# A change to a kernel

A Trainium2 kernel in raw Bass. Each change is traced through the code before it is run; then its result is given, and at the end why.

## The inputs

From the reference program:

~~~python
D_MODEL = 1024
BATCH = 1
SEQ = 256
DEPTH = 1
N_META = 16
EPS = 1e-6
BLOCK = 128
D_RNN = D_MODEL
RG_BLOCKS = 8
RG_BS = D_RNN // RG_BLOCKS
CONV_W = 4
RG_C = 8.0
MLA_HEADS = 16
Q_LORA = 384
KV_LORA = 256
QK_NOPE = 64
QK_ROPE = 32
V_DIM = 64
ROPE_BASE = 10000.0
PEER_HEADS = 8
PEER_NKEYS = 128
PEER_EXPERTS = PEER_NKEYS * PEER_NKEYS
PEER_QDIM = 256
PEER_TOPK = 16
IN_SIZES = (D_RNN, D_RNN, Q_LORA, KV_LORA, QK_ROPE, D_MODEL, D_MODEL)
IN_SPLITS = tuple(int(s) for s in np.cumsum(IN_SIZES)[:-1])
D_IN = int(sum(IN_SIZES))
DEPTH_2 = 2
N_A_LAYERS = DEPTH_2 // 2
N_B_LAYERS = DEPTH_2 - N_A_LAYERS
HEAD_DIM = 64
SB_HEADS = D_MODEL // HEAD_DIM
SWA_Q_HEADS = D_MODEL // HEAD_DIM
SWA_KV_HEADS = 4
SWA_GROUP = SWA_Q_HEADS // SWA_KV_HEADS
WINDOW = 128
Q_BLOCK = 128
D_FF = 2816
ROPE_THETA = 10000.0
RMS_EPS = 1e-6
FFN_RES_SCALE = 0.5
_drawn_inputs = setup_inputs
def setup_inputs(seed=0):
    out = dict(first_inputs(seed))
    for name, value in second_inputs(seed + 1).items():
        if name != "x":
            out[name + "_2"] = value
    return out
def setup_inputs(seed=0):
    import zlib
    import numpy as np
    out = dict(_drawn_inputs(seed))
    spreads = {}
    factors = {'norm1_g': 3.878,
     'rg_ba': 8.0,
     'rg_bx': 7.241,
     'q_norm_g': 7.607,
     'kv_norm_g': 7.747,
     'final_g': 4.714,
     'ffn1_norm_2': 4.788,
     'mix_norm_2': 3.901,
     'ffn2_norm_2': 5.967,
     'kv_norm_2': 8.0,
     'swa_sinks_2': 53.056,
     'final_norm_2': 8.289}
    for name, (base, spread) in spreads.items():
        noise = np.random.default_rng([zlib.crc32(name.encode()), seed]).standard_normal(out[name].shape)
        drawn = base * np.exp(spread * noise) if base else spread * noise
        out[name] = __import__('jax').numpy.asarray(drawn.astype(out[name].dtype))
    for name, factor in factors.items():
        out[name] = (out[name] * factor).astype(out[name].dtype)
    return out
~~~

## The kernel

This version passes the check below. Parts that the changes do not touch are left out, as marked.

~~~python
import numpy as np
import concourse.bass as bass
from concourse import mybir
from contextlib import ExitStack
F32 = mybir.dt.float32
F32R = mybir.dt.float32r
U32 = mybir.dt.uint32
ALU = mybir.AluOpType
ACT = mybir.ActivationFunctionType
AX = mybir.AxisListType
P = 128
D = 1024
C = D // P
S = 256
META = 16
T = S + META
TP = 384
EPS = 1e-6
QL, KVL = 384, 256
H, NOPE, ROPE, VD = 16, 64, 32, 64
FF = 2816
NF = FF // P
FH = NF // 2
PH, NKEY, TOPK = 8, 128, 16
TAB = 1281
RAW = 4
TILE = P * 16
# ... lines 28 to 31 left out
def ring_order():
# ... lines 33 to 41 left out
    first, width, pair, res, count, order, part, pairs_of = {}, {}, {}, {}, {}, [], {}, {}
    for name, blocks, cols, pairs in stages:
        first[name], width[name], pair[name], res[name], count[name] = b, cols, r, n, blocks
        order.append(name)
        part[name], pairs_of[name] = m, pairs
# ... lines 47 to 50 left out
    return first, width, pair, res, count, order, part, pairs_of
FIRST, WIDTH, PAIR, RES, BLOCKS, ORDER, PART, PAIRS_OF = ring_order()
END = FIRST[ORDER[-1]] + BLOCKS[ORDER[-1]]
NORMS = [("n1", C), ("cq", QL // P), ("ckv", KVL // P), ("n2", C), ("final1", 0), ("f0", C), ("mix0", C),
         ("f1", C), ("kv", C), ("f2", C), ("mix1", C), ("f3", C), ("final2", 0)]
# ... lines 56 to 61 stand in the diff
        ("mix1", C), ("kv", C), ("final2", C)]
NV = sum(n for _, n in VECS)
class Chain:
    def __init__(self, eng, sem):
        self.eng, self.sem, self.n, self.off = eng, sem, 0, 0
    def link(self, ins):
        self.n += 1
        ins.then_inc(self.sem, 1)
        self.eng.wait_ge(self.sem, self.n + self.off)
# ... lines 71 to 78 left out
def program(nc, w, out, stop):
    ctx = ExitStack()
    with ctx:
        def sb(name, cols, dt=F32):
            return ctx.enter_context(nc.sbuf_tensor(name, [P, cols], dt))
        def sem(name):
            return ctx.enter_context(nc.semaphore(name))
# ... lines 86 to 89 left out
        op_hi, op_lo = sb("op_hi", 24 * S, F32R), sb("op_lo", 24 * S, F32R)
        h_all = sb("h_all", C * T)
        arena = sb("arena", 11520)
        half = sb("half", C * S)
        tmp = sb("tmp", 1088)
        acc = [sb(f"acc{i}", T) for i in range(2)]
        tables = sb("tables", TAB + 4 * P)
        keys = sb("keys", 2 * NKEY)
        small = sb("small", TOPK + H)
        picks = sb("picks", 4 * 2 * TOPK)
        vecs = sb("vecs", NV)
        lam_t = sb("lam_t", 8 * C)
        soft = sb("soft", 24 + 1 + H)
        eps = sb("eps", 1)
        bank = [ctx.enter_context(nc.psum_tensor(f"bank{i}", [P, 512], F32)) for i in range(8)]
        def chunks(t, n, width, at=0):
            return t[:, at:at + n * width].rearrange("p (c t) -> p c t", t=width)
        h_t = chunks(h_all, C, T)
        hs = h_t[:, :, META:T]
        xf = [tmp[:, 0:T], tmp[:, T:2 * T]]
        sg = [tmp[:, 544:800], tmp[:, 800:1056]]
        xn = (chunks(xn_hi, C, T), chunks(xn_lo, C, T))
# ... lines 112 to 121 left out
        xc = chunks(arena, C, T, 2200)
# ... lines 123 to 136 left out
        ones, ident, tri, swap = (tables[:, TAB + P * i:TAB + P * (i + 1)] for i in range(4))
        sb_mask, swa_mask = tables[:, 0:384], tables[:, 384:769]
        cos2, sin2 = tables[:, 769:769 + S], tables[:, 769 + S:TAB]
        pulled = [arena[:, 2 * D * n:2 * D * (n + 1)] for n in range(4)]
        x_tok = chunks(arena, 2, D, 8 * D)
        x_f = chunks(half, C, S)
        q_s = [half[:, 512 * n:512 * (n + 1)] for n in range(2)]
        q_at = [pulled[3][:, 0:512], q_s[1]] + [q_s[n % 2] for n in range(2, PH)]
        product = half[:, D:2 * D]
        scratch = arena[:, 10 * D:11520]
        diag = [tmp[:, P * n:P * (n + 1)] for n in range(2)]
        y_tok = chunks(arena, 2, D)
# ... lines 149 to 154 stand in the diff
        az, sp_t, wt = ([arena[:, 7680 + 768 * a + 384 * n:8064 + 768 * a + 384 * n] for n in range(2)] for a in range(3))
        four = (bank[4], bank[5], bank[2], bank[3])
        o2 = y_rnn
        k_sh, v_sh, k_raw = chunks(arena, 2, S), chunks(arena, 2, S, 512), chunks(arena, 2, S, 1024)
        q_sw, q_half = chunks(arena, C, S, 2048), chunks(arena, C, S, 4096)
        sw_p = [arena[:, 6144 + 386 * n:6530 + 386 * n] for n in range(4)]
        sw_pt = [arena[:, 7688 + 384 * n:8072 + 384 * n] for n in range(2)]
        V_AT, at = {}, 0
        for name, n in VECS:
            V_AT[name] = (at, n)
# ... lines 165 to 168 left out
        cl, ncl = lam_t[:, 0:C], lam_t[:, C:2 * C]
        names, at = {}, 0
        for name, n in (("s", NKEY), ("cand", 256), ("left", 256), ("hit", 256), ("t1", 16), ("t2", 16), ("i1", 16),
                        ("i2", 16), ("f1", 16), ("f2", 16), ("best", 16), ("at", 16), ("hi", 16), ("lo", 16),
                        ("fh", 16), ("fl", 16), ("e1", 16), ("e2", 16), ("neg", 1), ("sum", 1), ("rs", 1)):
# ... lines 174 to 179 left out
        hi_done, lo_done = sem("hi_done"), sem("lo_done")
        even_done, odd_done = sem("even_done"), sem("odd_done")
        act_read, dve_read = sem("act_read"), sem("dve_read")
# ... lines 183 to 192 stand in the diff
        lru_act, lru_dve, lru_pool = sem("lru_act"), sem("lru_dve"), sem("lru_pool")
        y_f, y_hi, y_lo = sem("y_f"), sem("y_hi"), sem("y_lo")
        kr_in, kr_ready = sem("kr_in"), sem("kr_ready")
# ... lines 196 to 208 left out
        peer_h, h_scaled = sem("peer_h"), sem("h_scaled")
        gate_in, up_in = sem("gate_in"), sem("up_in")
        in_hi, in_lo = sem("in_hi"), sem("in_lo")
# ... lines 212 to 221 left out
        def each(eng, n, body, tail=0, per=RAW, peel=False):
            first = min(RAW, n - tail) if peel else 0
            for k in range(first):
                body(k, 0)
            turns = (n - tail - first) // per
            if turns >= 2:
                with eng.Fori(0, turns) as i:
                    for u in range(first, first + per):
                        body(u, i * (per // RAW) if per > RAW else i)
            else:
                turns = 0
            for k in range(first + per * turns, n):
                body(k, 0)
        block = ctx.enter_context(nc.Block())
# ... lines 236 to 246 stand in the diff
                    b = FIRST[name] + k
                    if b >= RAW:
                        sp.wait_ge(lo_done, b - RAW + 1 + 4 * i)
                    at = src[bass.ds(k + 4 * i, 1), :, :] if not isinstance(i, int) else src[k:k + 1, :, :]
                    sp.dma_start(raw[b % RAW][:, 0:cols], at.rearrange("a p n -> (a p) n"))\
                      .then_inc(landed[b % RAW], 16)
# ... lines 253 to 258 stand in the diff
            sp.wait_ge(*((h_scaled, C) if stop == "pq" else (h_scaled, 2 * C) if stop == ORDER[-1] else (h_new, RES[stop] + C)))
            sp.dma_start(out, hs).then_inc(stored, 16)
            sp.wait_ge(stored, 16)
        @block.gpsimd
        def _(pool):
            pool.memset(eps[:, :], EPS).then_inc(pads, 1)
            pool.memset(xrp[:, :, 0:3], 0.0).then_inc(pads, 1)
            for part in ckvn:
                pool.memset(part[:, :, T:TP].bitcast(F32), 0.0).then_inc(pads, 1)
            pool.wait_ge(lru_act, 1)
            nc.gpsimd.tensor_tensor(i_t[:, :, :], i_t[:, :, :], xc[:, :, :], ALU.mult).then_inc(lru_pool, 1)
            pool.wait_ge(lru_pool, 1)
# ... lines 271 to 277 stand in the diff
                    q = TOPK * n + s
                    if q >= 4:
                        pool.wait_ge(row_used, q - 3)
# ... lines 281 to 285 left out
        def _(pe):
            def mm3(o, wt, x, first=True, last=True):
# ... lines 288 to 298 left out
            def odd_free(r, i=0):
                if r >= 2:
                    pe.wait_ge(dve_read, r - 1 + 4 * i)
            def pair_stage(name, x, n=T, norm=None, after=None):
                def body(k, i):
                    b, r = FIRST[name] + k, PAIR[name] + k
                    split_ready(name, k, i)
                    for c, free, done in ((0, even_free, even_done), (1, odd_free, odd_done)):
                        free(r, i)
# ... lines 308 to 325 stand in the diff
                nc.tensor.matmul(o[:, 0:n], ones, a[:, 0:n], start=True, stop=True).then_inc(ss_done, 1)
            def residual_stage(name, x, ready):
                def body(k, i):
                    b = FIRST[name] + k
                    split_ready(name, k, i)
                    for c in range(2):
# ... lines 332 to 334 left out
                        for kk in range(C):
                            if k == 0 and c == 0:
                                pe.wait_ge(*ready(kk))
                            last = mm3(bank[4 + n % 2][:, 0:S], tiles(b, C * c + kk), (x[0][:, kk, :], x[1][:, kk, :]),
# ... lines 339 to 347 stand in the diff
                pe.wait_ge(conv_lo, c + 1)
                x = conv[0][:, c, :], conv[1][:, c, :]
                even_free(r)
# ... lines 351 to 353 left out
            pair_stage("lat", xn)
            pair_stage("gr", xs, n=S, after=lambda k: (norm_sum("cq", S), norm_sum("ckv", T)) if k == 1 else None)
            for k in range(4):
                split_ready("uq", k, 0)
                for c in range(4):
                    r = PAIR["uq"] + 2 * k + c // 2
                    (odd_free if c % 2 else even_free)(r)
                    for kk in range(3):
                        if k == 0 and c == 0:
                            pe.wait_ge(xlo_done, SPLIT0["cq"] + kk + 1)
                        last = mm3(bank[2 * (r % 2) + c % 2][:, 0:S], tiles(FIRST["uq"] + k, 3 * c + kk),
                                   (cqn[0][:, kk, :], cqn[1][:, kk, :]), kk == 0, kk == 2)
                    last.then_inc(odd_done if c % 2 else even_done, 1)
            split_ready("uk", 0, 0)
            for c in range(C):
                r = PAIR["uk"] + c // 2
                (odd_free if c % 2 else even_free)(r)
                for kk in range(2):
                    if c == 0:
                        pe.wait_ge(xlo_done, SPLIT0["ckv"] + kk + 1)
                    last = mm3(bank[2 * (r % 2) + c % 2][:, 0:T], tiles(FIRST["uk"], 2 * c + kk),
                               (ckvn[0][:, kk, 0:T], ckvn[1][:, kk, 0:T]), kk == 0, kk == 1)
                last.then_inc(odd_done if c % 2 else even_done, 1)
            split_ready("uv", 0, 0)
            wv = chunks(w_hi[FIRST["uv"] % 2], 2, D), chunks(w_lo[FIRST["uv"] % 2], 2, D)
            for t in range(3):
                r = PAIR["uv"] + t
                for hf, free, done in ((0, even_free, even_done), (1, odd_free, odd_done)):
                    free(r)
                    for kk in range(2):
                        last = mm3(bank[2 * (r % 2) + hf][:, :],
# ... lines 385 to 387 left out
                    last.then_inc(done, 1)
# ... lines 389 to 430 left out
            def mix(k, i):
# ... lines 432 to 434 left out
                for kk in range(C):
                    last = mm3(bank[2 * (r % 2)][:, 0:S], tiles(b, kk), (xs[0][:, kk, :], xs[1][:, kk, :]),
# ... lines 437 to 440 left out
                for kk in range(C):
                    if k == 0 and kk == 0:
                        pe.wait_ge(y_lo, 1)
                    last = mm3(bank[2 * (r % 2) + 1][:, 0:S], tiles(b, C + kk), (y[0][:, kk, :], y[1][:, kk, :]),
# ... lines 445 to 450 left out
            def token_major():
                for t in range(2):
                    for c in range(C):
                        last = nc.tensor.transpose(bank[4 + 2 * t + c // 4][:, P * (c % 4):P * (c % 4 + 1)],
                                                   x_f[:, c, P * t:P * t + P], ident)
                    last.then_inc(xt_ps, 1)
            def query_part(h, n):
                c, kk = n // C, n % C
# ... lines 459 to 462 left out
                last = mm3(bank[h % 2][:, S * c:S * c + S], tiles(FIRST["pq"] + h, n),
# ... lines 464 to 466 left out
            def key_scores(h):
# ... lines 468 to 470 left out
                for t in range(2):
                    for c in range(2):
                        last = nc.tensor.matmul(bank[2 + h % 2][:, P * (2 * t + c):P * (2 * t + c + 1)],
# ... lines 474 to 476 left out
            def add_rows(n, s, i):
                q = 16 * n + s
                pe.wait_ge(diag_done, q + 1 + (0 if isinstance(i, int) else 4 * i))
                for f in range(2):
                    last = nc.tensor.matmul(bank[4 + 2 * (n % 2) + f][:, :], diag[s % 2],
# ... lines 482 to 612 left out
            def swap_halves_of(k):
# ... lines 614 to 617 left out
                for c in range(2):
                    last = nc.tensor.matmul(bank[4 + k % 2][:, S * c:S * c + S], swap, q_sw[:, 2 * k + c, :],
# ... lines 620 to 633 left out
            def sw_transposes(h):
# ... lines 635 to 637 left out
                for n, at in enumerate((0, P + 2, 2 * P + 2)):
                    last = nc.tensor.transpose(bank[6 + h % 2][:, P * n:P * n + P], sw_p[h % 4][:, at:at + P], ident)
# ... lines 640 to 663 left out
        def _(act):
            chain = Chain(act, act_step)
            def round_block(b, cols, i=0):
                act.wait_ge(landed[b % RAW], 16 * (b // RAW + 1) + 16 * i)
                nc.scalar.activation(w_hi[b % 2][:, 0:cols], raw[b % RAW][:, 0:cols], ACT.Copy).then_inc(hi_done, 1)
# ... lines 669 to 682 left out
            def round_next(name, k, i=0):
# ... lines 684 to 689 left out
                elif b >= 2:
                    prev = ORDER[ORDER.index(name) - 1]
                    act.wait_ge(*done_of(prev, BLOCKS[prev] - 1))
                round_block(b, WIDTH[nxt], i)
            def stage_start(name):
                prev = ORDER[ORDER.index(name) - 1]
                act.wait_ge(*done_of(prev, BLOCKS[prev] - 1))
            def pair_stage(name, body, start=True, tail=0, before=None, after=None, norm=None):
                if start:
                    stage_start(name)
                def step(k, i):
# ... lines 701 to 704 left out
                        norm_root(norm)
                    r = PAIR[name] + k
                    act.wait_ge(even_done, r + 1 + 4 * i)
# ... lines 708 to 714 stand in the diff
                def hi(m, i=0):
                    act.wait_ge(xf_done, SPLIT0[norm] + m + 1 + 2 * i)
                    copy(part(xn_hi, T * m, S, i, 2 * T), sg[m % 2]).then_inc(xhi_done, 1)
                def step(k, i):
                    round_next(name, k, i)
                    if norm and k >= 1 and not (halves and k % 2):
                        for m in (k // 2 - 1,) if halves else (2 * k - 2, 2 * k - 1):
                            hi(m, i)
                each(act, BLOCKS[name], step, 1, peel=norm is not None)
# ... lines 724 to 726 left out
            def copy(o, x):
                return nc.scalar.activation(o, x, ACT.Copy)
            def norm_root(name, n=S, size=D):
# ... lines 730 to 732 left out
                act.wait_ge(ss_done, j + 1)
                nc.scalar.activation(acc[j % 2][:, 0:n], bank[6 + j % 2][:, 0:n], ACT.Sqrt, bias=eps[:, :],
                                     scale=1.0 / size).then_inc(sd_done, 1)
            def part(t, at, n, i=0, step=0):
                return t[:, at:at + n] if isinstance(i, int) else t[:, bass.ds(at + step * i, n)]
            def norm_hi(name, n, dst, size=D):
                if name not in AFTER:
                    norm_root(name, n, size)
# ... lines 741 to 753 stand in the diff
                copy(xrp[:, 2 * k, 3:3 + T], ps[:, 0:T]).then_inc(act_read, 1)
            def conv_parts(k):
                for c in (2 * k, 2 * k + 1):
                    act.wait_ge(conv_done, c + 1)
                    copy(conv[0][:, c, :], xc[:, c, :]).then_inc(conv_hi, 1)
            pair_stage("xr", xr, start=False, after=lambda k: conv_parts(k - 2) if k >= 2 else None)
# ... lines 760 to 767 left out
            act.wait_ge(dve_read, PAIR["lat"])
            nc.scalar.activation(i_t[:, :, :], i_t[:, :, :], ACT.Sigmoid).then_inc(lru_act, 1)
            def lat(k, i, ps):
                dst = (ckvf[:, 0, :], kr_raw, cqf[:, 1, :])[k]
                src = ps[:, 0:T] if k < 2 else ps[:, META:T]
# ... lines 773 to 779 stand in the diff
                    last.then_inc(lru_act, 1)
                if k == 1:
                    act.wait_ge(lru_act, 2)
                    for c in range(C):
                        last = nc.scalar.activation(r_t[:, c, :], r_t[:, c, :], ACT.Tanh, scale=ncl[:, c:c + 1])
                    last.then_inc(lru_act, 1)
            pair_stage("lat", lat, before=decay)
            def gr_in(k, i, ps):
                copy(gr[:, 2 * k, :], ps[:, 0:S]).then_inc(act_read, 1)
# ... lines 789 to 794 left out
            act.wait_ge(dve_read, PAIR["uq"])
# ... lines 796 to 799 left out
            copy(y_rnn[0], gr[:, :, :]).then_inc(y_hi, 1)
            for k in range(4):
                if k:
                    round_next("uq", k)
                for c in (0, 2):
# ... lines 805 to 807 left out
                    if k < 2:
                        m = 4 * k + c
                        copy(qh[0:64, 2 * m, :], ps[0:64, 0:S])
                        copy(qh[0:64, 2 * m + 1, :], ps[64:128, 0:S]).then_inc(act_read, 1)
                    else:
                        if r - PAIR["uq"] >= 5:
                            act.wait_ge(rope_in, 4 * (r - PAIR["uq"] - 4))
                        copy(sg[0], ps[:, 0:S]).then_inc(act_read, 1)
            round_next("uk", 0)
            for m in range(4):
# ... lines 818 to 821 left out
                copy(kh[0:64, 4 * m + 1, :], ps[64:128, 0:T]).then_inc(act_read, 1)
# ... lines 823 to 882 left out
            def expert_weights(n):
                h, t = n // 2, n % 2
                act.wait_ge(top_max, n + 1)
                nc.scalar.activation(gw[h % 2][:, 16 * t:16 * t + 16], top["best"], ACT.Exp, bias=top["neg"],
                                     accum_out=top["sum"]).then_inc(top_exp, 1)
# ... lines 888 to 901 left out
            for t in range(2):
                act.wait_ge(xt_ps, t + 1)
                copy(x_tok[:, t, 0:512], bank[4 + 2 * t][:, :]).then_inc(xt_read, 1)
# ... lines 905 to 925 left out
                    chain.loop(2, 8, lambda i: [coefficient(n, 8 + s, i) for s in range(4)])
                if n % 2 and n // 2 + 2 < PH:
                    round_next("pq", n // 2 + 2)
# ... lines 929 to 950 stand in the diff
            def qk_in(k, i, ps):
                copy(part(arena, 2 * S * k, S, i, 8 * S), ps[:, 0:S]).then_inc(act_read, 1)
# ... lines 953 to 956 left out
            def over_rms(norm, o, ps, t):
                act.wait_ge(rs_done, NORM[norm] + 1)
                return nc.scalar.activation(o, ps, ACT.Copy, scale=acc[NORM[norm] % 2][:, S + t:S + t + 1])
# ... lines 960 to 975 left out
            def sb_take(m, i):
                act.wait_ge(sbo_done, 2 * m + 2 + 4 * i)
                copy(part(op_hi, S * m, S, i, 2 * S), bank[m % 2][:, 0:S]).then_inc(sbo_hi, 1)
# ... lines 979 to 992 left out
            pair_stage("kvk", lambda k, i, ps: copy(k_raw[:, 0, :], ps[:, 0:S]).then_inc(act_read, 1), norm="kv")
# ... lines 994 to 997 left out
            def sink(h, i):
                act.wait_ge(w_sc, h + 1 + 4 * i)
                src = sinks[:, h:h + 1] if isinstance(i, int) else soft[:, bass.ds(25 + h + 4 * i, 1)]
# ... lines 1001 to 1043 left out
        def _(dve):
# ... lines 1045 to 1047 left out
            def part(t, at, n, i=0, step=0):
                return t[:, at:at + n] if isinstance(i, int) else t[:, bass.ds(at + step * i, n)]
# ... lines 1050 to 1059 left out
            def pair_stage(name, body, tail=0, after=None, norm=None):
                def step(k, i):
# ... lines 1062 to 1070 left out
            def square_sum(name, src, n, c, count):
                j = NORM[name]
                a = acc[j % 2][:, 0:n]
                if c == 0:
                    ins = v.tensor_tensor(a, src, src, ALU.mult)
                else:
                    link(v.tensor_tensor(xf[0][:, 0:n], src, src, ALU.mult))
                    ins = v.tensor_tensor(a, a, xf[0][:, 0:n], ALU.add)
                if c == count - 1:
                    ins.then_inc(ss_in, 1)
                else:
                    link(ins)
# ... lines 1083 to 1088 left out
            def norm_apply(name, src, n, dst, full=None):
# ... lines 1090 to 1100 left out
                for c in range(count):
# ... lines 1102 to 1104 left out
                    if name in AFTER:
                        ins = v.tensor_scalar(whole(c), src[:, c, :], vec(name, c), None, ALU.mult)
                    else:
                        ins = v.scalar_tensor_tensor(whole(c), src[:, c, :], vec(name, c), a, ALU.mult, ALU.mult)
# ... lines 1109 to 1112 left out
            def residual_stage(name, norm, scale=1.0):
# ... lines 1114 to 1118 left out
                def chunk(m, i):
                    n = RES[name] + m
                    dve.wait_ge(res_done, n + 1 + 2 * i)
                    hc = h_t[:, m, META:T] if isinstance(i, int) else h_all[:, bass.ds(T * m + META + 2 * T * i, S)]
                    v.scalar_tensor_tensor(hc, bank[4 + n % 2][:, 0:S], scale, hc, ALU.mult, ALU.add).then_inc(h_new, 1)
                    dve.wait_ge(h_new, n + 1 + 2 * i)
                    if after:
                        gain = vec(norm, m) if isinstance(i, int) else vecs[:, bass.ds(V_AT[norm][0] + m + 2 * i, 1)]
                        v.tensor_scalar(sg[m % 2], hc, gain, None, ALU.mult).then_inc(xf_done, 1)
                    link(v.tensor_tensor(xf[0][:, 0:S], hc, hc, ALU.mult))
                    ins = v.tensor_tensor(a, a, xf[0][:, 0:S], ALU.add)
                    if m == C - 1 and isinstance(i, int):
                        ins.then_inc(ss_in, 1)
                    else:
                        link(ins)
                def lo(m, i=0):
                    dve.wait_ge(xhi_done, SPLIT0[norm] + m + 1 + 2 * i)
                    v.tensor_tensor(part(xn_lo, T * m, S, i, 2 * T), sg[m % 2],
                                    part(xn_hi, T * m, S, i, 2 * T).bitcast(F32), ALU.subtract).then_inc(xlo_done, 1)
                    dve.wait_ge(xlo_done, SPLIT0[norm] + m + 1 + 2 * i)
                def step(k, i):
                    rest_next(name, k, i)
                    if after and k >= 1 and not (halves and k % 2):
                        for m in (k // 2 - 1,) if halves else (2 * k - 2, 2 * k - 1):
                            lo(m, i)
                    for m in () if halves and k % 2 == 0 else (k // 2,) if halves else (2 * k, 2 * k + 1):
                        chunk(m, i)
                if halves:
                    for k in range(RAW):
                        step(k, 0)
                    chain.loop(2, 4, lambda i: [step(RAW + k, i) for k in range(RAW)])
                for k in range(3 * RAW if halves else 0, BLOCKS[name]):
                    step(k, 0)
# ... lines 1152 to 1175 stand in the diff
                v.tensor_copy(xrp[:, 2 * k + 1, 3:3 + T], ps[:, 0:T]).then_inc(dve_read, 1)
            def convolve(k):
                dve.wait_ge(act_read, PAIR["xr"] + k + 1)
                dve.wait_ge(dve_read, PAIR["xr"] + k + 1)
                dve.wait_ge(pads, 2)
                for c in (2 * k, 2 * k + 1):
                    y = xc[:, c, :]
                    link(v.tensor_scalar(y, xrp[:, c, 0:T], vec("cw0", c), vec("cb", c), ALU.mult, ALU.add))
                    for t in (1, 2, 3):
                        ins = v.scalar_tensor_tensor(y, xrp[:, c, t:t + T], vec(f"cw{t}", c), y, ALU.mult, ALU.add)
                        ins.then_inc(conv_done, 1) if t == 3 else link(ins)
# ... lines 1187 to 1196 left out
            pair_stage("xr", xr, after=after_xr)
# ... lines 1198 to 1200 left out
            rest_next("gates", 0)
            for c in range(C):
                r = PAIR["gates"] + c
# ... lines 1204 to 1209 stand in the diff
            pair_stage("lat", lat)
            def recurrence(k):
                if k == 0:
                    dve.wait_ge(lru_act, 3)
                    dve.wait_ge(lru_pool, 2)
                    v.scalar_tensor_tensor(r_t[:, :, :], xc[:, :, :], 1.0, r_t[:, :, :], ALU.add, ALU.mult)\
                     .then_inc(lru_dve, 1)
                    dve.wait_ge(dve_read, PAIR["gr"])
# ... lines 1218 to 1222 left out
                if k == 1:
                    dve.wait_ge(lru_act, 4)
                    link(v.tensor_tensor(i_t[:, :, :], i_t[:, :, :], r_t[:, :, :], ALU.mult))
                    for c in range(C):
                        ins = v.tensor_tensor_scan(xc[:, c, :], a_t[:, c, :], i_t[:, c, :], 0.0, ALU.mult, ALU.add)
# ... lines 1228 to 1231 left out
            def gr_in(k, i, ps):
                v.tensor_copy(gr[:, 2 * k + 1, :], ps[:, 0:S]).then_inc(dve_read, 1)
            pair_stage("gr", gr_in, after=recurrence)
            dve.wait_ge(lru_act, 5)
            v.tensor_tensor(gr[:, :, :], gr[:, :, :], xc[:, :, META:T], ALU.mult).then_inc(y_f, 1)
# ... lines 1237 to 1241 left out
            for g in range(H // 8):
                ins = v.tensor_copy(kh[64:96, 8 * g:8 * g + 8, :],
                                    kr_rot[0:32, :].unsqueeze(1).to_broadcast([32, 8, T]))
            ins.then_inc(kr_ready, 1)
# ... lines 1246 to 1367 left out
            def experts(n):
# ... lines 1369 to 1398 left out
                v.scalar_tensor_tensor(expert[h % 2][:, 16 * t:16 * t + 16], top["e1"], float(NKEY), top["e2"],
                                       ALU.mult, ALU.add).then_inc(expert_in, 1)
                dve.wait_ge(expert_in, n + 1)
            def dot(n, s, i):
# ... lines 1403 to 1408 left out
                v.tensor_tensor_reduce(out=product, in0=pulled[s % 4][:, 0:D], in1=x_tok[:, n % 2, :], scale=1.0, scalar=0.0,
                                       op0=ALU.mult, op1=ALU.add, accum_out=dots[:, s % 4:s % 4 + 1]).then_inc(dot_done, 1)
# ... lines 1411 to 1432 left out
                if n % 2 and n // 2 + 2 < PH:
                    rest_next("pq", n // 2 + 2)
            for t in range(2):
# ... lines 1436 to 1450 stand in the diff
                dve.wait_ge(sd_done, j + 1)
                v.reciprocal(a, a).then_inc(rs_done, 1)
                dve.wait_ge(rs_done, j + 1)
                for c in range(C):
                    v.scalar_tensor_tensor(hs[:, c, :], hs[:, c, :], vec(name, c), a, ALU.mult, ALU.mult).then_inc(h_scaled, 1)
            norm_in_place("final1")
            if stop == "pq":
# ... lines 1458 to 1465 stand in the diff
                    norm_apply(norm, hs, S, xq)
                    between()
                def up(k, i, ps):
                    r, n = PAIR[f"ffi{f}"] + k, NF * f + k
                    dve.wait_ge(even_done, r + 1 + 4 * i)
                    v.tensor_tensor(xf[k % 2][:, 0:S], bank[2 * (r % 2)][:, 0:S], rms, ALU.mult).then_inc(gate_in, 1)
                    dve.wait_ge(odd_done, r + 1 + 4 * i)
                    v.tensor_tensor(u, ps[:, 0:S], rms, ALU.mult).then_inc(up_in, 1)
# ... lines 1474 to 1489 stand in the diff
                return
            inverse = acc[NORM["mix0"] % 2]
            def qk_in(k, i, ps):
                v.tensor_tensor(part(arena, 2 * S * k + S, S, i, 8 * S), ps[:, 0:S], inverse[:, 0:S], ALU.mult)\
                 .then_inc(dve_read, 1)
                dve.wait_ge(act_read, PAIR["qk"] + k + 1 + 4 * i)
                q = part(arena, 2 * S * k, S, i, 8 * S)
# ... lines 1497 to 1500 left out
            for t in range(2):
                r = PAIR["sbv"] + t
                dve.wait_ge(odd_done, r + 1)
                v.tensor_scalar(sv[:, t, 512:D], bank[2 * (r % 2) + 1][:, :], inverse[:, S + t:S + t + 1], None, ALU.mult)\
                 .then_inc(dve_read, 1)
# ... lines 1506 to 1519 left out
            def softplus(h, i):
# ... lines 1521 to 1524 left out
                v.scalar_tensor_tensor(sp_t[u % 2], zm[u], 0.0, az[u % 2], ALU.max, ALU.add).then_inc(sp_done, 1)
            def sb_rest(m, i):
                dve.wait_ge(sbo_hi, m + 1 + 2 * i)
                v.tensor_tensor(part(op_lo, S * m, S, i, 2 * S), bank[m % 2][:, 0:S],
                                part(op_hi, S * m, S, i, 2 * S).bitcast(F32), ALU.subtract).then_inc(sbo_lo, 1)
# ... lines 1530 to 1630 left out
def rope_tables(n, dim, base, reps):
    half = dim // 2
# ... lines 1633 to 1642 left out
    xr, gr, cq, ckv, kr, g_rnn, g_att, _ = np.split(a["w_in"][0], cuts, axis=1)
    w["xr"] = tiles_of(xr, 2)
# ... lines 1645 to 1662 left out
        layer, which = n // 2, n % 2 + 1
# ... lines 1664 to 1671 left out
    kk, kv = np.split(a["kv_w_2"], 2, axis=1)
# ... lines 1673 to 1691 left out
    w["small"] = np.concatenate([np.tile(np.arange(TOPK, dtype=f), (P, 1)), np.tile(sinks, (P, 1))], axis=1)
    before = np.where(p < p.T, f(0), no)
# ... lines 1694 to 1709 left out
~~~

## The check

Each version is built for the chip and then run in the instruction-level simulator with its race detector on. The run must end, and the outputs must be finite and agree with the reference within bounds. A version can fail by a data race, a semaphore race, a deadlock, NaN or inf, wrong values, a read of memory that it has not written, or a refusal by the build. The simulator fills memory that was never written with NaN and refuses most reads of bytes that still belong to an earlier tile.

## Change 1, to the kernel above

~~~diff
--- before.py
+++ after.py
@@ -56,6 +56,8 @@
 NORM = {name: j for j, name in enumerate([name for name, _ in NORMS if name != "f2"])}
 NORM["f2"] = NORM["kv"]
 SPLIT0 = {name: sum(c for _, c in NORMS[:j]) for j, (name, _) in enumerate(NORMS)}
+BY_CHUNK = {"n1": 0, "final1": 1, "f0": 2}
+SUMMED = {name: sum(NORM[n] <= NORM[name] for n, _ in NORMS if n not in BY_CHUNK and n != "f2") for name in NORM}
 AFTER = ("f0", "mix0", "f1", "kv", "f2", "mix1", "f3")
 VECS = [("n1", C), ("cq", 3), ("ckv", 2), ("cw0", C), ("cw1", C), ("cw2", C), ("cw3", C), ("cb", C), ("ba", C),
         ("bx", C), ("lam", C), ("n2", C), ("final1", C), ("f0", C), ("f1", C), ("f2", C), ("f3", C), ("mix0", C),
@@ -149,6 +151,7 @@
         gw = [picks[:, 32 * n:32 * n + 32] for n in range(2)]
         expert = [picks[:, 64 + 32 * n:96 + 32 * n].bitcast(U32) for n in range(2)]
         xq = (xn[0][:, :, 0:S], xn[1][:, :, 0:S])
+        squares1, squares2 = xc, chunks(half, C, S)
         qk = chunks(arena, 2 * C, S)
         sv = chunks(arena, 2, D, 4096)
         zm = [arena[:, 6144 + 384 * n:6528 + 384 * n] for n in range(4)]
@@ -183,10 +186,11 @@
         res_done = sem("res_done")
         part_done = sem("part_done")
         h_new = sem("h_new")
+        sq_done = sem("sq_done")
         ss_in, ss_done = sem("ss_in"), sem("ss_done")
         sd_done, rs_done = sem("sd_done"), sem("rs_done")
         xf_done, xhi_done, xlo_done = sem("xf_done"), sem("xhi_done"), sem("xlo_done")
-        const_in, x_in = sem("const_in"), sem("x_in")
+        first_in, const_in, x_in = sem("first_in"), sem("const_in"), sem("x_in")
         pads = sem("pads")
         lam_e, lam_c = sem("lam_e"), sem("lam_c")
         conv_done, conv_hi, conv_lo = sem("conv_done"), sem("conv_hi"), sem("conv_lo")
@@ -236,11 +240,8 @@
         @block.sync
         def _(sp):
             sp.dma_start(h_t[:, :, :], w["x_t"]).then_inc(x_in, 16)
-            sp.dma_start(tables[:, 0:960], w["tables1"]).then_inc(const_in, 16)
-            sp.dma_start(tables[:, TAB:], w["squares"]).then_inc(const_in, 16)
-            sp.dma_start(keys[:, :], w["keys"]).then_inc(const_in, 16)
-            sp.dma_start(small[:, :], w["small"]).then_inc(const_in, 16)
-            sp.dma_start(vecs[:, :], w["vecs"]).then_inc(const_in, 16)
+            sp.dma_start(tables[:, TAB:], w["squares"]).then_inc(first_in, 16)
+            sp.dma_start(vecs[:, :], w["vecs"]).then_inc(first_in, 16)
             def load(name):
                 src, cols = w[name], WIDTH[name]
                 def body(k, i):
@@ -253,6 +254,10 @@
                 each(sp, BLOCKS[name], body)
             for name in ORDER[:ORDER.index(stop) + 1]:
                 load(name)
+                if name == "xr":
+                    sp.dma_start(tables[:, 0:960], w["tables1"]).then_inc(const_in, 16)
+                    sp.dma_start(keys[:, :], w["keys"]).then_inc(const_in, 16)
+                    sp.dma_start(small[:, :], w["small"]).then_inc(const_in, 16)
                 if name == "pq":
                     sp.wait_ge(h_new, RES["out1"] + C)
                     sp.dma_start(tables[:, 0:TAB], w["tables2"]).then_inc(tables2_in, 16)
@@ -271,7 +276,7 @@
             pool.wait_ge(conv_lo, C)
             pool.wait_ge(lru_act, 2)
             nc.gpsimd.tensor_tensor(xc[:, :, :], a_t[:, :, :], a_t[:, :, :], ALU.mult).then_inc(lru_pool, 1)
-            pool.wait_ge(ss_in, NORM["n2"] + 1)
+            pool.wait_ge(ss_in, SUMMED["n2"])
             for n in range(2 * PH):
                 pool.wait_ge(expert_in, n + 1)
                 for s in range(TOPK):
@@ -308,18 +313,27 @@
                         o = bank[2 * (r % 2) + c][:, 0:n]
                         for kk in range(C):
                             if norm and k == 0 and c == 0:
-                                if norm in AFTER and norm != "f2" and kk == C - 1:
+                                if norm in AFTER and norm not in ("f2", "f0") and kk == C - 1:
                                     norm_sum(norm, S)
                                 pe.wait_ge(xlo_done, SPLIT0[norm] + kk + 1)
                             last = mm3(o, tiles(b, C * c + kk), (x[0][:, kk, :], x[1][:, kk, :]), kk == 0, kk == C - 1)
                         last.then_inc(done, 1)
+                        if norm == "f0" and k == 0 and c == 0:
+                            norm_sum(norm, S)
                     if after:
                         after(k)
                 each(pe, BLOCKS[name], body, per=2 * RAW, peel=norm is not None)
             def norm_sum(name, n):
                 j = NORM[name]
                 a, o = acc[j % 2], bank[6 + j % 2]
-                pe.wait_ge(ss_in, j + 1)
+                if name in BY_CHUNK:
+                    for c in range(C):
+                        pe.wait_ge(sq_done, C * BY_CHUNK[name] + c + 1)
+                        last = nc.tensor.matmul(o[:, 0:n], ones, (squares1 if name == "n1" else squares2)[:, c, :],
+                                                start=c == 0, stop=c == C - 1)
+                    last.then_inc(ss_done, 1)
+                    return
+                pe.wait_ge(ss_in, SUMMED[name])
                 if name in ("mix0", "kv"):
                     for t in range(2):
                         nc.tensor.matmul(o[:, S + t:S + t + 1], a[:, P * t:P * t + P], ones[:, 0:1], start=True, stop=True)
@@ -339,9 +353,10 @@
                                        kk == 0, kk == C - 1)
                         last.then_inc(res_done, 1)
                 each(pe, BLOCKS[name], body, per=2 * RAW)
-            pe.wait_ge(const_in, 80)
+            pe.wait_ge(first_in, 32)
             norm_sum("n1", T)
             pair_stage("xr", xn, norm="n1")
+            pe.wait_ge(const_in, 48)
             split_ready("gates", 0, 0)
             for c in range(C):
                 r = PAIR["gates"] + c
@@ -708,7 +723,7 @@
                     body(k, i, bank[2 * (r % 2)])
                     if after:
                         after(k)
-                each(act, BLOCKS[name], step, tail, peel=norm is not None)
+                each(act, BLOCKS[name], step, tail, peel=norm is not None or name == "ffi2")
             def residual_stage(name, norm=None):
                 stage_start(name)
                 halves = name.startswith("ffo")
@@ -741,13 +756,18 @@
                 for c in range(dict(NORMS)[name]):
                     act.wait_ge(xf_done, SPLIT0[name] + c + 1)
                     copy(dst[0][:, c, 0:n], xf[c % 2][:, 0:n]).then_inc(xhi_done, 1)
-            act.wait_ge(const_in, 80)
+            def squares(name, src, n, ready, dst):
+                for c in range(C):
+                    act.wait_ge(ready, c + 1 if ready is not x_in else 16)
+                    nc.scalar.activation(dst[:, c, 0:n], src[:, c, :], ACT.Square).then_inc(sq_done, 1)
+            squares("n1", h_t, T, x_in, squares1)
             act.wait_ge(pads, 1)
+            round_block(0, TILE)
+            norm_hi("n1", T, xn)
+            act.wait_ge(first_in, 32)
             lam = vecs[:, V_AT["lam"][0]:V_AT["lam"][0] + C]
             chain.link(nc.scalar.activation(lam_t[:, 0:C], lam, ACT.Abs))
             nc.scalar.activation(lam_t[:, 0:C], lam_t[:, 0:C], ACT.Exp, scale=-1.0).then_inc(lam_e, 1)
-            round_block(0, TILE)
-            norm_hi("n1", T, xn)
             def xr(k, i, ps):
                 if k == 0:
                     act.wait_ge(pads, 2)
@@ -773,7 +793,7 @@
                 copy(dst, src).then_inc(act_read, 1)
             def decay(k):
                 if k == 0:
-                    act.wait_ge(lam_c, 1)
+                    act.wait_ge(lam_c, 2)
                     act.wait_ge(act_read, PAIR["lat"])
                     for c in range(C):
                         last = nc.scalar.activation(a_t[:, c, :], r_t[:, c, :], ACT.Exp, scale=cl[:, c:c + 1])
@@ -929,22 +949,28 @@
             for t in range(2):
                 act.wait_ge(row_used, 16 * (2 * PH - 1 + t))
                 copy(y_tok[:, t, 0:512], bank[4 + 2 * t][:, :]).then_inc(y_tok_act, 1)
+            squares("final1", hs, S, peer_h, squares2)
             norm_root("final1", S, D)
             if stop == "pq":
                 return
             def swiglu(f, norm, following):
+                def hi(k, i):
+                    act.wait_ge(dve_read, PAIR[f"ffi{f}"] + k + 1 + 4 * i)
+                    copy(part(op_hi, S * k, S, i, 4 * S), xf[k % 2][:, 0:S]).then_inc(in_hi, 1)
                 def up(k, i, ps):
-                    r = PAIR[f"ffi{f}"] + k
-                    act.wait_ge(dve_read, r - 1 + 4 * i)
+                    if k:
+                        hi(k - 1, i)
                     act.wait_ge(gate_in, NF * f + k + 1 + 4 * i)
                     nc.scalar.activation(sg[k % 2], xf[k % 2][:, 0:S], ACT.Silu).then_inc(act_read, 1)
-                    act.wait_ge(dve_read, r + 1 + 4 * i)
-                    copy(part(op_hi, S * k, S, i, 4 * S), xf[k % 2][:, 0:S]).then_inc(in_hi, 1)
                 if norm == "f2":
                     norm_hi(norm, S, xq)
                 pair_stage(f"ffi{f}", up, norm=norm if norm != "f2" else None)
+                hi(NF - 1, 0)
                 residual_stage(f"ffo{f}", following)
-            norm_hi("f0", S, xq)
+            for c in range(C):
+                act.wait_ge(xf_done, SPLIT0["f0"] + c + 1)
+                copy(xq[0][:, c, :], xf[c % 2][:, 0:S]).then_inc(xhi_done, 1)
+                nc.scalar.activation(squares2[:, c, :], hs[:, c, :], ACT.Square).then_inc(sq_done, 1)
             swiglu(0, "f0", "mix0")
             if stop == "ffo0":
                 return
@@ -1152,24 +1178,8 @@
                 if after:
                     for m in (C - 1,) if halves else (C - 2, C - 1):
                         lo(m)
-            dve.wait_ge(const_in, 80)
-            dve.wait_ge(lam_e, 1)
-            e, z, z2, q, lam = (lam_t[:, C * n:C * n + C] for n in (0, 2, 3, 4, 5))
-            link(v.tensor_scalar(z2, e, 2.0, None, ALU.add))
-            link(v.reciprocal(z2, z2))
-            link(v.tensor_tensor(z, z2, e, ALU.mult))
-            link(v.tensor_tensor(z2, z, z, ALU.mult))
-            link(v.tensor_scalar(q, z2, 1.0 / 17, None, ALU.mult))
-            for n in (15, 13, 11, 9, 7, 5, 3):
-                link(v.scalar_tensor_tensor(q, q, 1.0 / n, z2, ALU.add, ALU.mult))
-            link(v.scalar_tensor_tensor(q, q, 1.0, z, ALU.add, ALU.mult))
-            link(v.tensor_scalar(lam, vecs[:, V_AT["lam"][0]:V_AT["lam"][0] + C], -1.0, 0.0, ALU.mult, ALU.max))
-            link(v.scalar_tensor_tensor(lam, q, 2.0, lam, ALU.mult, ALU.add))
-            v.tensor_scalar(ncl, lam, 8.0, None, ALU.mult).then_inc(lam_c, 1)
-            v.tensor_scalar(cl, lam, -8.0, None, ALU.mult).then_inc(lam_c, 1)
             dve.wait_ge(x_in, 16)
-            for c in range(C):
-                square_sum("n1", h_t[:, c, :], T, c, C)
+            dve.wait_ge(first_in, 32)
             rest_of_block(0, TILE)
             norm_apply("n1", h_t, T, xn)
             def xr(k, i, ps):
@@ -1204,6 +1214,21 @@
                 dve.wait_ge(odd_done, r + 1)
                 v.tensor_scalar(i_t[:, c, :], bank[2 * (r % 2) + 1][:, 0:T], vec("bx", c), None, ALU.add)\
                  .then_inc(dve_read, 1)
+            dve.wait_ge(lam_e, 1)
+            e, z, z2, q, lam = (lam_t[:, C * n:C * n + C] for n in (0, 2, 3, 4, 5))
+            link(v.tensor_scalar(z2, e, 2.0, None, ALU.add))
+            link(v.reciprocal(z2, z2))
+            link(v.tensor_tensor(z, z2, e, ALU.mult))
+            link(v.tensor_tensor(z2, z, z, ALU.mult))
+            link(v.tensor_scalar(q, z2, 1.0 / 17, None, ALU.mult))
+            for n in (15, 13, 11, 9, 7, 5, 3):
+                link(v.scalar_tensor_tensor(q, q, 1.0 / n, z2, ALU.add, ALU.mult))
+            link(v.scalar_tensor_tensor(q, q, 1.0, z, ALU.add, ALU.mult))
+            link(v.tensor_scalar(lam, vecs[:, V_AT["lam"][0]:V_AT["lam"][0] + C], -1.0, 0.0, ALU.mult, ALU.max))
+            link(v.scalar_tensor_tensor(lam, q, 2.0, lam, ALU.mult, ALU.add))
+            v.tensor_scalar(ncl, lam, 8.0, None, ALU.mult).then_inc(lam_c, 1)
+            v.tensor_scalar(cl, lam, -8.0, None, ALU.mult).then_inc(lam_c, 1)
+            dve.wait_ge(const_in, 48)
             def lat(k, i, ps):
                 dst = (ckvf[:, 1, :], cqf[:, 0, :], cqf[:, 2, :])[k]
                 v.tensor_copy(dst, ps[:, 0:T] if k < 1 else ps[:, META:T]).then_inc(dve_read, 1)
@@ -1436,15 +1461,10 @@
                 dve.wait_ge(row_used, 16 * (2 * PH - 1 + t))
                 v.tensor_copy(y_tok[:, t, 512:D], bank[5 + 2 * t][:, :]).then_inc(y_tok_dve, 1)
             dve.wait_ge(y_back, 1)
-            a = acc[NORM["final1"] % 2][:, 0:S]
-            link(v.memset(a, 0.0))
             for c in range(C):
-                hc = hs[:, c, :]
-                v.tensor_tensor(hc, hc, bank[c // 2][:, S * (c % 2):S * (c % 2) + S], ALU.add).then_inc(peer_h, 1)
-                dve.wait_ge(peer_h, c + 1)
-                link(v.tensor_tensor(xf[0][:, 0:S], hc, hc, ALU.mult))
-                ins = v.tensor_tensor(a, a, xf[0][:, 0:S], ALU.add)
-                ins.then_inc(ss_in, 1) if c == C - 1 else link(ins)
+                v.tensor_tensor(hs[:, c, :], hs[:, c, :], bank[c // 2][:, S * (c % 2):S * (c % 2) + S], ALU.add)\
+                 .then_inc(peer_h, 1)
+            dve.wait_ge(peer_h, C)
             def norm_in_place(name):
                 j = NORM[name]
                 a = acc[j % 2][:, 0:S]
@@ -1458,8 +1478,6 @@
                 return
             dve.wait_ge(h_scaled, C)
             norm_apply("f0", hs, S, xq)
-            for c in range(C):
-                square_sum("f0", hs[:, c, :], S, c, C)
             def swiglu(f, norm, following, between=None):
                 rms, u = acc[NORM[norm] % 2][:, 0:S], acc[(NORM[norm] + 1) % 2][:, 0:S]
                 if norm == "f2":
@@ -1474,16 +1492,21 @@
                     dve.wait_ge(up_in, n + 1 + 4 * i)
                     dve.wait_ge(act_read, r + 1 + 4 * i)
                     v.tensor_tensor(xf[k % 2][:, 0:S], sg[k % 2], u, ALU.mult).then_inc(dve_read, 1)
+                def lo(k, i):
+                    n = NF * f + k
                     dve.wait_ge(in_hi, n + 1 + 4 * i)
                     v.tensor_tensor(part(op_lo, S * k, S, i, 4 * S), xf[k % 2][:, 0:S],
                                     part(op_hi, S * k, S, i, 4 * S).bitcast(F32), ALU.subtract).then_inc(in_lo, 1)
                     dve.wait_ge(in_lo, n + 1 + 4 * i)
                 def step(k, i):
                     rest_next(f"ffi{f}", k, i)
+                    if k:
+                        lo(k - 1, i)
                     if k == 0 and norm != "f2":
                         inverse_rms(norm)
                     up(k, i, bank[2 * ((PAIR[f"ffi{f}"] + k) % 2) + 1])
                 each(dve, NF, step, peel=True)
+                lo(NF - 1, 0)
                 residual_stage(f"ffo{f}", following, 0.5)
             swiglu(0, "f0", "mix0")
             if stop == "ffo0":
~~~

### Trace

1. The hunks, in order.
 - Module: `BY_CHUNK` and `SUMMED` are new counting tables.
 - Aliases: `squares1 = xc` (arena from column 2200) and `squares2` (all of `half`).
 - Semaphores `sq_done` and `first_in` are new.
 - SP: `squares` and `vecs` load on `first_in`. `tables1`, `keys` and `small` load on `const_in` after the `xr` loads.
 - Pool: its `ss_in` wait becomes `SUMMED["n2"]`.
 - PE: `norm_sum` for n1, final1 and f0 becomes eight accumulating matmuls. The f0 sum follows the first c=0 group. The first waits change.
 - ACT: `ffi2` is peeled. Squares are made on ACT. The lam work comes after the n1 norm, and the `lam_c` wait becomes 2. Inside `swiglu`, `hi` runs one trip late.
 - DVE: the lam polynomial moves after gates. Three square sums are removed. `lo` runs one trip late.

2. `SUMMED` by hand. `NORM` gives n1 0, cq 1, ckv 2, n2 3, final1 4, f0 5, mix0 6, f1 7, kv 8 (f2 also 8), mix1 9, f3 10, final2 11. Leaving out n1, final1, f0 and f2, the counts are cq 1, ckv 2, n2 3, mix0 4, f1 5, kv 6, mix1 7, f3 8, final2 9. The DVE no longer raises `ss_in` for the three chunked norms, so the third increment is n2, which Pool's wait of 3 matches. `ss_done` still rises once per norm, so `act.wait_ge(ss_done, j + 1)` holds.

3. `sq_done`. ACT raises it 8 times each for n1, final1 and f0, in that order. PE waits for `C * BY_CHUNK[name] + c + 1`: 1..8, 9..16, 17..24. One engine produces every increment, so no other increment can meet a wait. The counts close.

4. The first-load semaphores. `first_in` has two DMAs and every wait is 32. `const_in` has three and every printed wait is 48. The Trainium skill's DMA page says only the full 16 per transfer means landed data, and these waits ask for the full totals. Could SP be held before the second batch? The `xr` loads wait on `lo_done` only for `b >= RAW`. The residual work that raises it needs `squares`, `vecs`, `x_t` and the raw blocks, never `const_in`. PE's `const_in` wait comes after `xr`, and the DVE's after gates. No cycle.

5. Who reads early constants? PE's n1 sum reads `ones` after `first_in` 32. The DVE's `norm_apply` reads `vec` after `first_in` 32. ACT's Abs reads `vecs` after `act.wait_ge(first_in, 32)`. ACT's Sqrt reads `eps` after `pads` 1, since that wait stays ahead of `norm_hi`. `h_t` is read by ACT after `x_in` 16. Closed by those lines.

6. `squares1`. Chunk c is 272 columns; 8 chunks fill arena 2200..4376. Only `xc` owns that span at this point: `xrp` takes 8 × 275 = 2200 columns, if its left-out line starts at 0, and it carried live pads beside `xc` already. The next printed writer is `convolve`, after `act_read` and `dve_read` of its `xr` trip, which follow `even_done`/`odd_done` from PE matmuls issued after the n1 sum. The skill's tensor page says MATMULs complete in program order, so the squares have been read. Operands are fp32 SBUF, legal for matmul; ACT's Square of SBUF to SBUF is legal too.

7. The accumulation group: `start=c == 0, stop=c == C - 1` in bank 6 (n1, final1) or bank 7 (f0). The loop emits no other matmul between its trips, so nothing clears the bits in mid-group. ACT reads the bank only after the last matmul's `ss_done`.

8. lam. ACT raises `lam_e` after the n1 norm; the DVE waits for it only after gates. Does ACT need `lam_c` before the DVE can reach gates' end? ACT's wait is in `decay`, in stage `lat`, while the DVE makes lam before `pair_stage("lat", lat)`. No cycle. `ncl` is written first and `cl` second; the new wait of 2 covers both. `cl` shares columns with `e`, but it is written last, after linked reads.

9. final1. DVE adds into `hs` chunk c and raises `peer_h`; ACT squares chunk c after `peer_h` c+1. `half` earlier held `x_f`, the queries and `product`. PE's reads of it precede the last `row_used` increments ACT has waited for; the DVE's `product` writes precede `peer_h`. Does bank 6 conflict? `add_rows` with n odd wrote it and ACT copied it out before squaring, so PE's `sq_done` 9 comes after that copy. The DVE reads only banks 0..3 at this time. `hs` is scaled only after `sd_done`, hence after all squares.

10. f0. ACT waits `xf_done`, copies the high part, then squares `hs` into `squares2`. The old squares were consumed: ACT's `norm_root("final1")` waited for their `ss_done`. `hs` is not rewritten until `ffo0`, whose PE results follow the f0 sum, so ACT's reads are covered. PE runs 8 triples, raises `even_done`, then sums into bank 7, then runs c=1. ACT's norm root waits on `ss_done`, and PE needs nothing from that root before issuing the sum. `peel` keeps k=0 static. Acc[1] is now written first by ACT's Sqrt; `u` is acc[0], so they do not clash.

11. `swiglu`, first trips. ACT trip 0: Silu 0. DVE trip 0: gate 0 to xf[0], up to `u`, product 0 after `act_read`, `dve_read`. ACT trip 1: `hi(0)` waits `dve_read` PAIR+1, raises `in_hi`, then waits gate 1. DVE trip 1: `lo(0)` waits `in_hi`, then gate 1. ACT issues `hi` before its gate wait, so the two cannot block each other.
 Is `u` overwritten early? Trip 1 writes it after `lo(0)`, which waits on `in_hi`, which follows product 0. Is xf[0] reused early at trip 2? `lo(0)` waited `in_lo` in trip 1. For sg[k%2], the removed wait `r - 1` is replaced by `hi(k-1)`'s wait at PAIR+k. At k=0 the `gate_in` wait follows earlier DVE work, and the last printed sg reader, a residual `lo`, waits `xlo_done`.

12. Middle and last trips. NF is 22: four peeled, (22-4)//4 = 4 turns over u = 4..7, then 20 and 21 static. At u=4, i=0, `hi(3)` uses xf[1], offset 3S, wait PAIR+4; at i=3 it is block 15. Static k=20 calls `hi(19, 0)`. After the loop, `hi(21, 0)` waits PAIR+22 and `lo(21, 0)` its `in_hi`. Blocks 0..21 occur once each. Without peeling, `if k:` would drop `hi` at u=0 of later turns. ACT passes no norm for f2, and `or name == "ffi2"` restores the peel; the DVE already has `peel=True`.

13. PE buffer release: the even bank is read by gate k, before Silu's `act_read`; the odd bank is read before `dve_read`. Both still rise once per trip. ACT's rounding stays ahead of `hi` in each step, and the DVE's `rest_next` ahead of `lo`, so block supply does not depend on later trips. The left-out `round_next` body cannot be checked in full.

14. Weighing. No fault was found. The riskiest new access is ACT's squares in `half` at final1, closed by `act.wait_ge(row_used, ...)` together with the `peer_h` wait; next is the one-trip delay of `hi`, closed by the ffi2 peel. Any left-out wait on `ss_in` or `const_in` would be the remaining danger. The forecast is that the version passes.

Verdict before the run: it passes the check (chance of passing: 88 in 100).

### Result

The version passed the check.

## Why change 1 passed

A near version failed with a data race:

~~~text
RaceCondition: Single-core race (core 0)
READ(lam_t) without proper synchronization with prior op WRITE(lam_t) which is DVE instruction #92, but this READ is only synchronized with DVE instructions through #91.
Prior Instruction I-15741 : DVE TensorScalarPtr out=[dt.float32@lam_t_set:[[64, 128], [1, 8]]] in=[dt.float32@lam_t_set+40:[[64, 128], [1, 8]], -8] op0=AluOpType.mult reverse0=False op1=AluOpType.bypass reverse1=False apply_transpose=False is_tensor_scalar_addr=False is_scalar_tensor_tensor=False is_tensor_tensor_scan=False negate_second_output=False  update:S[lam_c]++1
[cut]
~~~

From that version to this one:

~~~diff
--- before.py
+++ after.py
@@ -794,5 +794,5 @@
             def decay(k):
                 if k == 0:
-                    act.wait_ge(lam_c, 1)
+                    act.wait_ge(lam_c, 2)
                     act.wait_ge(act_read, PAIR["lat"])
                     for c in range(C):
~~~

The place most easily broken is the hand-over of `cl` and `ncl` from the DVE to ACT. The change moves the lam polynomial from ahead of `norm_apply("n1", h_t, T, xn)` to after gates, just before `pair_stage("lat", lat)`. It ends with two writes, `ncl` then `cl`, each raising `lam_c` by 1. In `decay`, ACT's first Exp reads `scale=cl[:, c:c + 1]`, so it needs the second write; `act.wait_ge(lam_c, 2)` waits for it.

The near version waits for 1, which the `ncl` write alone meets. Its message names the DVE write with factor -8 into `lam_t` from `lam_t_set+40` (`lam` starts at column 5 × 8 = 40) with `S[lam_c]++1`: that is `cl`, #92. ACT was ordered only through #91, which by the code's order is `ncl`. The reader is cut off; likely it is that Exp.

A wait of 1 also stood in the passing kernel. There the polynomial preceded the n1 norm on the DVE, so ACT's later waits on DVE work, likely `act.wait_ge(xf_done, ...)` in `norm_hi`, already covered `cl`. The move takes that cover away. The deciding rule, that a wait does not cover the engine's writes after the increment it counts, comes from the code and the message.

On a chip. No chip run of this version is shown, and a pass in the simulator leaves that open.

The trace in hindsight. The forecast was right. Step 8 decided it: "`ncl` is written first and `cl` second; the new wait of 2 covers both" is exactly what the near run confirms. It did not say why 1 had been enough before, and step 14 ranked the squares in `half` as riskiest instead. Steps 6 and 13 lean on left-out lines (the arena aliases and `xrp`'s start; the `round_next` body), as does step 14's doubt about unseen `ss_in` or `const_in` waits; the pass settles these for the simulator only.

To carry over. When a producer block moves later on its engine, recount each wait on its semaphore against the increment of the value actually read. A low count may have been safe only because later waits on that engine covered the rest.
